# A change to a kernel

A Trainium2 kernel in raw Bass. Each change is traced through the code before it is run; then its result is given, and at the end why.

## The inputs

From the reference program:

~~~python
D_MODEL = 1024
BATCH = 1
SEQ = 512
DEPTH = 2
POOL_GROUPS = 4
POOL_GROUP_DIM = 64
POOL_WINDOWS = (2, 4, 8, 16)
D_POOL = POOL_GROUPS * POOL_GROUP_DIM
D_CONV = 256
CONV_WIDTH = 31
N_HEADS = 8
N_KV_HEADS = 2
HEAD_DIM = 64
D_ATTN = N_HEADS * HEAD_DIM
D_KV = N_KV_HEADS * HEAD_DIM
IDX_HEADS = 8
IDX_DIM = 64
TOPK_MAX = 256
Q_BLOCK = 128
ROPE_THETA = 10000.0
N_BRANCH = 3
IN_SIZES = (D_POOL, 2 * D_CONV, D_ATTN, D_KV, D_KV, IDX_HEADS * IDX_DIM, IDX_DIM, IDX_HEADS, N_BRANCH * D_MODEL)
D_IN = sum(IN_SIZES)
D_FF = 2816
FFN_CONV_WIDTH = 3
LN_EPS = 1e-5
DEEPNORM_ALPHA = (2 * DEPTH) ** 0.25
DEEPNORM_BETA = (8 * DEPTH) ** -0.25
GRID_W = 64
CTX_LEN = 256
N_EVEN = (DEPTH + 1) // 2
N_ODD = DEPTH // 2
EPS = 1e-6
RWKV_HEAD = 64
RWKV_HEADS = (3 * D_MODEL // 4) // RWKV_HEAD
RWKV_W = RWKV_HEADS * RWKV_HEAD
LORA_W = 64
LORA_A = 64
FOUR_GROUPS = 4
FOUR_W = D_MODEL - RWKV_W
FOUR_GROUP_W = FOUR_W // FOUR_GROUPS
MIX_W = RWKV_W + FOUR_W
RWKV_GN_EPS = 64e-5
def setup_inputs(seed=0):
    out = dict(first_inputs(seed))
    for name, value in second_inputs(seed + 1).items():
        if name != "x":
            out[name + "_2"] = value
    return out
def setup_inputs(seed=0):
    import zlib
    import numpy as np
    out = dict(_drawn_inputs(seed))
    spreads = {}
    factors = {'b_in': 4.073,
     'conv_dw_b': 5.036,
     'conv_ln_g': 8.0,
     'conv_ln_b': 8.0,
     'ffn_dw_b': 4.527,
     'ev_w2_2': 5.599,
     'ev_lnx_b_2': 4.477}
    for name, (base, spread) in spreads.items():
        noise = np.random.default_rng([zlib.crc32(name.encode()), seed]).standard_normal(out[name].shape)
        drawn = base * np.exp(spread * noise) if base else spread * noise
        out[name] = __import__('jax').numpy.asarray(drawn.astype(out[name].dtype))
    for name, factor in factors.items():
        out[name] = (out[name] * factor).astype(out[name].dtype)
    return out
~~~

## The kernel

This version passes the check below. Parts that the changes do not touch are left out, as marked.

~~~python
import math
from contextlib import ExitStack, contextmanager
import numpy as np
import concourse.bass as bass
from concourse import mybir
F32 = mybir.dt.float32
F32R = mybir.dt.float32r
I32 = mybir.dt.int32
ALU = mybir.AluOpType
ACT = mybir.ActivationFunctionType
AX_X = mybir.AxisListType.X
P = 128
D = 1024
KD = D // P
L = 512
# ... lines 16 to 20 left out
HEADS, HEAD_DIM = 8, 64
# ... lines 22 to 27 left out
CTX = 256
T2 = CTX + L
# ... lines 30 to 34 left out
CH = 64
# ... lines 36 to 47 left out
PI_IN = 3.1415925
def const_table():
    eye = np.eye(P)
    p = np.arange(P)
    t = {}
# ... lines 53 to 72 stand in the diff
    t["mean_head128"] = np.full((P, P), 1.0 / P)
    t["future"] = np.where(p[None, :] <= p[:, None], 0.0, FUTURE)
    t["masked"] = np.where(p[None, :] <= p[:, None], 0.0, MASKED)
    cut = np.zeros((P, 2, POOL_TAIL))
    for ch in range(2):
        for half in range(2):
# ... lines 79 to 84 stand in the diff
    for j in range(4):
        cls[:, j] = p % 4 == j
    cls[:, 4], cls[:, 5] = p % 2 == 0, p % 2 == 1
    t["lane"] = cls
    t["pick_pair"] = np.zeros((P, 2 * RW_HEADS - 2))
    t["pick_pair"][:64, RW_HEADS - 2] = t["pick_pair"][64:, RW_HEADS - 1] = 1.0 / 64
    t["pick_head"] = np.zeros((P, 2 * RET_HEADS - 1))
# ... lines 92 to 100 left out
    k64 = np.arange(64)
    ang = 2 * np.pi * np.outer(k64, k64) / 64
    bd = lambda m: np.kron(np.eye(2), m)
    t["dft_ch"] = np.concatenate([bd(np.cos(ang)), bd(np.sin(ang))], 1) / 8.0
    rc = np.stack([np.arange(L) // GRID_W, np.arange(L) % GRID_W], -1).astype(np.float32)
# ... lines 106 to 112 stand in the diff
        at += a.shape[1]
    return np.concatenate([a for a in t.values()], 1).astype(np.float32), widths
def dft_tables():
    out = []
    for n in (CTX, L):
        a = 2 * np.pi * (np.outer(np.arange(n), np.arange(n)) % n) / n
        out.append(np.stack([np.cos(a), -np.sin(a)]).astype(np.float32) / np.float32(math.sqrt(n)))
# ... lines 120 to 136 left out
class Used:
    sems, held, turn = [], None, 0
# ... lines 139 to 142 left out
def stage(nc, names, ahead=None):
    ctx = ExitStack()
    Used.turn = 1 - Used.turn
# ... lines 146 to 149 left out
    sems += [ctx.enter_context(nc.semaphore(f"{n}_{Used.turn}")) for n in names.split()]
# ... lines 151 to 166 left out
class Chain:
    def __init__(self, engine, sem):
        self.engine, self.sem, self.count = engine, sem, 0
    def then(self, instruction):
        self.count += 1
        instruction.then_inc(self.sem, 1)
        self.engine.wait_ge(self.sem, self.count)
# ... lines 174 to 189 left out
def load_columns(nc, rows, columns, psum, ident, vectors):
# ... lines 191 to 193 left out
    def transfer(engine, start):
        engine.wait_ge(rows_zeroed, 1)
        for view, tile, r, at in pieces[start::2]:
            k, width = view.shape
            engine.dma_start(rows[r:r + k, tile, at:at + width], view).then_inc(rows_landed, 16)
    with stage(nc, "rows_zeroed rows_landed transposed") as (block, sems):
        rows_zeroed, rows_landed, transposed = sems
        @block.vector
        def _(dve):
            nc.vector.memset(rows[:, :, :], 0.0).then_inc(rows_zeroed, 1)
# ... lines 204 to 213 left out
        def _(pe):
            pe.wait_ge(rows_landed, 16 * transfers)
# ... lines 216 to 218 left out
def layer_norm(nc, x, sq, stats, psum, mean_w, gain, bias, eps, silu=False, parts=None):
    K, T = x.shape[1], x.shape[2]
    mean, var = psum[:, 0:T], psum[:, 512:512 + T]
    with stage(nc, "mean_ready centered squared var_ready var_safe std_ready rstd_ready scaled result_ready rounded") as (block, sems):
# ... lines 223 to 250 left out
        def _(act):
# ... lines 252 to 256 left out
            for c in range(K):
                act.wait_ge(scaled, c + 1)
                nc.scalar.activation(x[:, c, :], x[:, c, :], ACT.Silu if silu else ACT.Identity,
                                     bias=bias[:, c:c + 1], scale=gain[:, c:c + 1]).then_inc(result_ready, 1)
# ... lines 261 to 341 left out
class Ahead:
    turn = 0
    def __init__(self, nc, ring, loads, split=0):
        Ahead.turn = (Ahead.turn + 1) % 3
        self.nc, self.ring, self.loads, self.split = nc, ring, loads, split
        self.held = ExitStack()
        self.sems = [self.held.enter_context(nc.semaphore(f"ahead{Ahead.turn}_landed{i}")) for i in range(ring.landing)]
# ... lines 349 to 360 left out
class Products:
    def __init__(self, nc, sems, ring, loads, groups, psum, regions, raw_tiles=(), both=(), ahead=None, pieces=1, need=None):
        self.nc, self.ring, self.loads, self.groups = nc, ring, loads, groups
        n = ring.landing
        self.landed = sems[:n]
        self.hi_done, self.first_lo_done, self.lo_done, self.ready, self.by_act, self.by_dve = sems[n:n + 6]
        self.more = sems[n + 6:]
        self.psum, self.regions, self.need = psum, regions, need
# ... lines 369 to 378 left out
        self.sent, self.made = (n, ahead.split) if ahead else (0, 0)
# ... lines 380 to 383 left out
    def names(ring, ahead=None):
        landed = "" if ahead else " ".join(f"weights_landed{i}" for i in range(ring.landing))
        return landed + " hi_done first_lo_done lo_done products_ready evacuated_act evacuated_dve "
# ... lines 387 to 389 left out
    def evacuated(self, g, who):
        return sum(x[2] == who for x in self.groups[:g + 1])
# ... lines 392 to 467 left out
        last = self.issue(pe, g, products, 0, raw, hi, lo, by_piece)
# ... lines 469 to 479 left out
        last = self.issue(pe, g, products[a:b], a, None, self.ring.hi[i], self.ring.lo[i], False)
# ... lines 481 to 505 left out
        step, convolved, activated, multiplied, rounded, parted = s.more[NormEnd.COUNT:]
# ... lines 507 to 577 left out
def between(nc, pool_in, pool_w, pw, pool_y, conv, o, sq, stats, psum, mean_w, col, parts, ahead):
# ... lines 579 to 582 left out
    V, S = nc.vector, nc.scalar
# ... lines 584 to 662 left out
        step, opened, merged_, rounded, rested = s.more
# ... lines 664 to 721 left out
def attention(nc, q, kd, qi, ki, v, wi, o, psum, common, ring, loads, groups, evacuate, ahead):
    ident = common["ident"]
    with ExitStack() as ctx:
# ... lines 725 to 741 left out
        with stage(nc, Products.names(ring, ahead) + names, ahead) as (block, sems):
            s = Products(nc, sems, ring, loads, groups, psum, [(4 * 512, 512), (5 * 512, 512)], ahead=ahead)
# ... lines 744 to 756 left out
            def _(pe):
# ... lines 758 to 770 left out
                def turn(b, h):
# ... lines 772 to 777 left out
                    last.then_inc(turned, 1)
# ... lines 779 to 805 left out
            def _(act):
                taken = 0
                def take_gates(stop):
                    nonlocal taken
                    while GATE_PARTS * (taken + 1) <= stop:
                        act.wait_ge(s.ready, taken + 1)
                        evacuate(taken, s.region(taken)).then_inc(s.by_act, 1)
                        s.split_hi(act, taken + ring.split)
                        taken += 1
                def rectify(b, i):
# ... lines 816 to 819 left out
                    nc.scalar.activation(relu[:, n % 2, 0:(b + 1) * P], logit_bank(n, (b + 1) * P), ACT.Relu,
                                         scale=(HEAD_DIM * HEADS) ** -0.5).then_inc(logits_taken, 1)
# ... lines 822 to 826 left out
                def take(b, h):
                    n = b * HEADS + h
                    act.wait_ge(turned, n + 1)
# ... lines 830 to 847 left out
            def _(dve):
                chain = Chain(dve, step)
                def weigh(b, i):
                    n, S, h = (b - 1) * HEADS + i, (b + 1) * P, i ^ 1
                    dve.wait_ge(logits_taken, n + 1)
                    if i == 0:
                        made = nc.vector.tensor_scalar(score[:, 0:S], relu[:, n % 2, 0:S], wi[:, b, h:h + 1], None, ALU.mult)
                    else:
                        dve.wait_ge(weighted, n)
                        made = nc.vector.scalar_tensor_tensor(score[:, 0:S], relu[:, n % 2, 0:S], wi[:, b, h:h + 1],
                                                              score[:, 0:S], ALU.mult, ALU.add)
                    made.then_inc(weighted, 1)
                def pick(b):
                    S = (b + 1) * P
# ... lines 862 to 868 left out
                def peak(b, h):
                    n, S = b * HEADS + h, (b + 1) * P
                    dve.wait_ge(scores_ready, n + 1)
                    if b:
                        dve.wait_ge(turned, n - HEADS + 1)
# ... lines 874 to 878 left out
                def norm(b, h):
                    S = (b + 1) * P
# ... lines 881 to 906 left out
def product_stage(nc, ring, loads, groups, psum, regions, evacuate, also_pe=None, also_dve=None,
                  also_act=None, more="", raw_tiles=(), both=()):
    with stage(nc, Products.names(ring) + more) as (block, sems):
        s = Products(nc, sems, ring, loads, groups, psum, regions, raw_tiles, both)
        @block.sync
        def _(sp):
            s.load(sp)
        @block.gpsimd
        def _(pool):
            s.split_lo(pool)
        @block.tensor
        def _(pe):
            for g in range(len(groups)):
                s.multiply(pe, g)
                if also_pe:
                    also_pe(pe, g, s)
        @block.scalar
        def _(act):
            for g, group in enumerate(groups):
                s.split_before(act, g)
                if group[2] == "act":
                    act.wait_ge(s.ready, g + 1)
                    evacuate(g, s.region(g)).then_inc(s.by_act, 1)
                if also_act:
                    also_act(act, g, s)
        @block.vector
        def _(dve):
            s.split_first(dve)
            if also_dve:
                also_dve(dve, s)
            for g, group in enumerate(groups):
                if evacuate and group[2] == "dve":
                    dve.wait_ge(s.ready, g + 1)
                    evacuate(g, s.region(g)).then_inc(s.by_dve, 1)
def dense(nc, offset, n_k, moving, step=256, columns=None, start=True, stop=True):
    def product(k, i, which, part):
        def issue(raw, hi, lo, region):
            at = offset + k * step
            to = region[:, columns[0]:columns[1]] if columns else region
# ... lines 946 to 963 left out
def transpose_in(nc, x_tokens, h, psum, ident, x_dram):
    with stage(nc, "x_landed turned taken") as (block, sems):
        x_landed, turned, taken = sems
# ... lines 967 to 971 left out
        def _(pe):
            pe.wait_ge(x_landed, 16)
            for c in range(KD):
                if c >= 4:
                    pe.wait_ge(taken, c - 3)
                for b in range(x_tokens.shape[1]):
                    last = nc.tensor.transpose(psum[:, (c % 4) * 512 + b * P:(c % 4) * 512 + (b + 1) * P],
                                               x_tokens[:, b, c * P:(c + 1) * P], ident)
                last.then_inc(turned, 1)
        @block.vector
        def _(dve):
            width = x_tokens.shape[1] * P
            for c in range(KD):
# ... lines 985 to 991 stand in the diff
        a, q = tmp[:, 0, :], tmp[:, 1, :]
        @block.sync
        def _(sp):
            sp.dma_start(pos_i[:, :], positions.partition_broadcast(P)).then_inc(positions_landed, 16)
            sp.wait_ge(made, 2)
            sp.dma_start(rope_dram, rope).then_inc(stored, 16)
            sp.wait_ge(stored, 16)
        @block.vector
        def _(dve):
            c = Chain(dve, step)
            dve.wait_ge(positions_landed, 16)
            c.then(nc.vector.tensor_copy(a, pos_i[:, :]))
            c.then(nc.vector.tensor_scalar(a, a, inv_freq, None, ALU.mult))
            c.then(nc.vector.tensor_scalar(q, a, float(np.float32(1 / (2 * math.pi))), ROUND, ALU.mult, ALU.add))
            c.then(nc.vector.tensor_scalar(q, q, ROUND, None, ALU.subtract))
            for part in (TWO_PI_1, TWO_PI_2, TWO_PI_3):
                c.then(nc.vector.scalar_tensor_tensor(a, q, -part, a, ALU.mult, ALU.add))
            nc.vector.tensor_scalar(a, a, PI_IN, -PI_IN, ALU.min, ALU.max).then_inc(reduced, 1)
            dve.wait_ge(reduced, 1)
            c.then(nc.vector.scalar_tensor_tensor(q, a, -1.0, a, ALU.mult, ALU.max))
            nc.vector.tensor_scalar(q, q, -1.0, math.pi / 2, ALU.mult, ALU.add).then_inc(cos_arg, 1)
# ... lines 1013 to 1023 stand in the diff
    row = 0
    def put(name, view):
        nonlocal row
        at[name] = row
# ... lines 1028 to 1049 left out
    ring = Ring(nc, whole, "weights", 2, KD * P)
    with ExitStack() as ctx:
# ... lines 1052 to 1058 left out
        wi = sb("w_idx", [P, QB, 8])
        pool_in = sb("pool_in", [P, 2, L])
        conv = sb("conv", [P, 2, L])
        with ExitStack() as inner:
            sbi = lambda name, shape: inner.enter_context(nc.sbuf_tensor(name, shape, F32))
# ... lines 1064 to 1069 stand in the diff
            plain = sbi("plain", [P, 3, L])
            keys_in, index_in, v_in = plain[:, 0, :], plain[:, 1, :], plain[:, 2, :]
            rows = rope_t[:, 0, 0:3 * P].rearrange("p (i n) -> p i n", n=P)
            pieces = row_pieces(vectors)
            groups, what, loads = [], [], []
            moving = moving_of(parts)
            def chunk(start, kind, i):
# ... lines 1077 to 1101 left out
            home = {"q": lambda i: q[:, i, :], "k": lambda i: keys_in, "ki": lambda i: index_in[0:KI_WI, :],
                    "qi": lambda i: qi[:, i, :], "v": lambda i: v_in}
            turns = []
            for g, (kind, i) in enumerate(what):
                if kind == "ki":
# ... lines 1107 to 1112 stand in the diff
            def evacuate(g, region):
                kind, i = what[g]
                if kind in home:
                    to = home[kind](i)
                    rows_ = slice(0, to.shape[0])
                    return nc.scalar.activation(to, region[rows_, :], ACT.Identity, bias=col("b_" + kind, i)[rows_, :])
                if kind == "conv_a":
                    return nc.scalar.activation(conv[:, i, :], region, ACT.Identity, bias=col("b_conv", i))
                if kind == "conv_g":
                    return nc.scalar.activation(conv_g[:, i, :], region, ACT.Sigmoid, bias=col("b_conv", 2 + i))
                if kind == "pool":
# ... lines 1124 to 1133 stand in the diff
                        k, width = view.shape
                        engine.dma_start(rows[r:r + k, tile, to:to + width], view).then_inc(rows_landed, 16)
                @block.sync
                def _(sp):
                    s.load(sp, 0, 2)
                    transfer(sp, 0)
                    sp.dma_start(rope[:, :, :], rope_dram).then_inc(rope_landed, 16)
# ... lines 1141 to 1146 left out
                def _(pe):
                    for g in range(len(groups)):
                        s.multiply(pe, g)
                        if g == 0:
                            pe.wait_ge(rows_landed, 16 * len(pieces))
                            for i in range(3):
                                last = nc.tensor.transpose(rotated[1][:, i * P:(i + 1) * P], rows[:, i, :], ident)
# ... lines 1154 to 1171 stand in the diff
                    for g in range(len(groups)):
                        s.split_before(act, g)
                        act.wait_ge(s.ready, g + 1)
# ... lines 1175 to 1180 stand in the diff
                                for c in range(2):
                                    act.dma_start(kd[64 * half:64 * half + 64, c, :], keys_in[64 * c:64 * c + 64, :]).then_inc(copies_landed, 16)
                        if g == index_copied:
                            act.wait_ge(turn_taken, turns_of(done_at["ki", 0])[1] + 1)
                            for half in range(2):
                                act.dma_start(ki[64 * half:64 * half + 64, :], index_in[0:HEAD_DIM, :]).then_inc(copies_landed, 16)
                    act.wait_ge(copies_landed, 16 * 6)
                @block.vector
                def _(dve):
                    chain = Chain(dve, step)
                    nc.vector.memset(rows[:, :, :], 0.0).then_inc(rows_zeroed, 1)
                    chain.then(nc.vector.memset(padded[:, :, 0:TAPS - 1], 0.0))
                    s.split_first(dve)
                    dve.wait_ge(columns_turned, 1)
                    nc.vector.tensor_copy(columns[:, 0:3 * P], rotated[1][:, 0:3 * P]).then_inc(columns_ready, 1)
# ... lines 1196 to 1209 stand in the diff
                        i, k = divmod(j, TAPS + 1)
                        if k == 0:
                            dve.wait_ge(s.by_act, s.evacuated(done_at[("conv_g", i)], "act"))
                            chain.then(nc.vector.tensor_tensor(padded[:, i, TAPS - 1:], conv[:, i, :], conv_g[:, i, :], ALU.mult))
                        elif k == 1:
                            chain.then(nc.vector.tensor_scalar(conv[:, i, :], padded[:, i, TAPS - 1:], col("conv_w", 2 * (TAPS - 1) + i),
# ... lines 1216 to 1223 left out
                    dve.wait_ge(rope_landed, 16)
# ... lines 1225 to 1231 left out
                    for i in range(2):
                        dve.wait_ge(s.by_act, s.evacuated(done_at[("pool", i)], "act"))
# ... lines 1234 to 1261 left out
        with ExitStack() as inner:
            sbi = lambda name, shape: inner.enter_context(nc.sbuf_tensor(name, shape, F32))
# ... lines 1264 to 1283 left out
    with whole, ExitStack() as inner:
        hidden = [inner.enter_context(nc.sbuf_tensor(n, [P, KF, L], F32R)) for n in ("hidden_hi", "hidden_lo")]
        stats = inner.enter_context(nc.sbuf_tensor("stats1", [P, L], F32))[:, :]
        with nc.sbuf_tensor("sq1", [P, KD, L], F32) as sq:
# ... lines 1288 to 1291 left out
        groups = [(i, dense(nc, 0, KD, moving_of(parts), step=P), "act") for i in range(n_up)]
# ... lines 1293 to 1298 left out
    with ExitStack() as inner:
        sq = inner.enter_context(nc.sbuf_tensor("sq2", [P, KD, L], F32))[:, :, :]
        stats = inner.enter_context(nc.sbuf_tensor("stats2", [P, L], F32))
# ... lines 1302 to 1309 left out
def modulation(nc, ctx, psum, fold, columns, at, mod, silu_c, w):
    ring = Ring(nc, ctx, "ada", 4, KD * 512, split=0)
    tiles, per_tile = 6 * DEPTH, 512 // P
    made_rows = ctx.enter_context(nc.sbuf_tensor("mod_rows", [P, 2, 512], F32))
    loads, groups = [], []
# ... lines 1315 to 1322 left out
        groups.append((i, [row_product(k) for k in range(KD)], "act"))
    turned_at = lambda i, c: (4 + i % 2) * 512 + 2 * c
    def evacuate(g, region):
        return nc.scalar.activation(made_rows[:, g % 2, :], region, ACT.Identity)
    def turn(pe, i, s):
        turned, taken = s.more
        pe.wait_ge(s.by_act, i + 1)
# ... lines 1330 to 1334 left out
        last.then_inc(turned, 1)
    def also_pe(pe, g, s):
        if g:
            turn(pe, g - 1, s)
        if g == tiles - 1:
            turn(pe, g, s)
    def also_act(act, g, s):
        if g:
            act.wait_ge(s.more[0], g)
    def also_dve(dve, s):
        turned, taken = s.more
        for i in range(tiles):
            dve.wait_ge(turned, i + 1)
# ... lines 1348 to 1354 left out
def rms_norm(nc, pieces, sq, stats, psum, mean_d):
    with stage(nc, "squared sum_ready safe root scaled rstd_ready") as (block, sems):
# ... lines 1357 to 1364 left out
        def _(act):
# ... lines 1366 to 1371 left out
            for (x, y, gain, bias, add_to), (a, b) in zip(pieces, spans):
                for c in range(KD):
                    i += 1
                    if add_to is None:
                        act.wait_ge(scaled, i)
                        nc.scalar.activation(y[:, c, :], y[:, c, :], ACT.Identity, bias=bias[:, c:c + 1],
                                             scale=gain[:, c:c + 1])
# ... lines 1379 to 1419 left out
def even_layer(nc, w, h, xc, common, psum, columns, at, mod, coef):
    ident = common["ident"]
# ... lines 1422 to 1424 left out
    with ExitStack() as ctx:
        sb = lambda name, shape: ctx.enter_context(nc.sbuf_tensor("second_" + name, shape, F32))
        u = sb("mixed_in", [P, 20, T2])
        with ExitStack() as inner:
            sbi = lambda name, shape: inner.enter_context(nc.sbuf_tensor("second_" + name, shape, F32))
            gated = sbi("gated", [P, 10, T2])
            with ExitStack() as inner2:
                parts = [inner2.enter_context(nc.sbuf_tensor(n, [P, KD, T2], F32R)) for n in ("hn_hi", "hn_lo")]
                with nc.sbuf_tensor("stats_e", [P, T2], F32) as stats:
# ... lines 1434 to 1437 left out
                mus = inner2.enter_context(nc.sbuf_tensor("mus", [P, 7, 20], F32))
# ... lines 1439 to 1445 left out
                def evacuate(g, region):
# ... lines 1447 to 1451 left out
                with stage(nc, names) as (block, sems):
                    s = Products(nc, sems, ring, loads, groups, psum, [(1024 * r + 1024 - T2, T2) for r in range(4)])
# ... lines 1454 to 1475 left out
                    def _(dve):
                        chain = Chain(dve, step_)
                        s.split_first(dve)
                        for g in range(20):
# ... lines 1480 to 1487 left out
                            for i, (dst, src, j) in enumerate(pairs):
                                made = nc.vector.scalar_tensor_tensor(dst, src, mus[:, j, g:g + 1], dst, ALU.mult, ALU.add)
# ... lines 1490 to 1553 left out
        last = nc.tensor.matmul(out[ps, :], lhsT[ps, :], rhs[ps, :], start=start, stop=stop)
# ... lines 1555 to 1558 left out
class Recurrence:
# ... lines 1560 to 1564 left out
    def __init__(self, nc, sems, i, buf, psum, eye, alone=False):
# ... lines 1566 to 1577 left out
    def made(self, item, n):
# ... lines 1579 to 1659 left out
    def dve(self, dve, item):
        what, g = self.ITEMS[item]
        b, V = self.buf, self.nc.vector
        if what == "mr":
            made = self.made(item, 2 * CH)
# ... lines 1665 to 1696 left out
def rwkv(nc, w, u_dram, o_dram, xc, common, psum, col, at, columns):
    passes = 2 * RW_PAIRS
    with ExitStack() as ctx:
# ... lines 1700 to 1705 left out
        reset, sg, cum, a, kk, e1, e2, e3, tmp = (sb(n, T2) for n in "reset sg cum a kk e1 e2 e3 tmp".split())
# ... lines 1707 to 1710 left out
        V, S, PE, G = nc.vector, nc.scalar, nc.tensor, nc.gpsimd
# ... lines 1712 to 1715 left out
        with stage(nc, "landed tanh_ready reset_ones") as (block, sems):
            landed, tanh_ready, reset_ones = sems
# ... lines 1718 to 1885 left out
        def products(i):
# ... lines 1887 to 1904 left out
            BANKS = 4
            bank_y, bank_w = lambda n: bank(n % 2, CH), lambda n: bank(2 + n % 2, 2 * CH)
            names = "unit_ready taken_act taken_dve wt_scaled wt_begun wf_begun masked y_ready y_taken w_ready w_added "
            with stage(nc, names + Terms.NAMES + Recurrence.NAMES) as (block, sems):
# ... lines 1909 to 1916 left out
                def _(pe):
# ... lines 1918 to 1922 left out
                    for n, (g, what) in enumerate(units):
                        if n >= BANKS:
                            pe.wait_ge(taken_act if by[n - BANKS] == "act" else taken_dve, taken_by(n - BANKS, by[n - BANKS]))
                        to = bank(n % BANKS, width[what])
# ... lines 1927 to 1999 left out
                def _(dve):
# ... lines 2001 to 2006 left out
                    for n, (g, what) in enumerate(units):
                        if by[n] == "dve":
                            dve.wait_ge(unit_ready, n + 1)
                            if what == "m":
                                made = V.tensor_tensor(buf.wb[:, slots(g), CH:], bank(n % BANKS, CH), over(pre_f + "1"), ALU.mult)
                            else:
                                dst = buf.ntrk[:, slots(g), :] if what == "kr" else buf.mats[:, slots(g), 0:2 * CH]
                                made = V.tensor_tensor(dst, bank(n % BANKS, 2 * CH), over(pair_mask), ALU.mult)
                            made.then_inc(taken_dve, 1)
# ... lines 2016 to 2072 left out
def even_finish(nc, w, o_dram, h, xc, xc_dram, gates_dram, psum, common, col, columns, at, coef):
    with ExitStack() as ctx:
# ... lines 2075 to 2082 left out
        with stage(nc, names) as (block, sems):
# ... lines 2084 to 2087 left out
            def _(sp):
                for c in range(RW_PAIRS):
                    sp.dma_start(u[:, c, :], o_dram[:, c, :]).then_inc(o_landed, 16)
                sp.dma_start(rows[:, :], w["head_rows"][:, 0:RW_PAIRS * P]).then_inc(rows_landed, 16)
# ... lines 2092 to 2094 left out
            def _(pe):
# ... lines 2096 to 2100 left out
                        last = nc.tensor.matmul(wide(psum, c % 2)[:, a:b], common["head_mean"], u[:, c, a:b], start=True, stop=True)
# ... lines 2102 to 2108 left out
                pe.wait_ge(rows_landed, 16)
# ... lines 2110 to 2146 left out
def over_tokens(nc, offset, parts, split, step=256):
    made = []
# ... lines 2149 to 2153 left out
    loads = [[(block_of(0, KD, width), wo[:, :, width * i:width * (i + 1)])] for i in range(D // width)]
# ... lines 2155 to 2157 left out
        groups = [(m // per, over_tokens(nc, (m % per) * P, parts, split, step=width), "act") for m in range(KD)]
        ring = Ring(nc, ctx, f"out{n}", 2, KD * width)
        product_stage(nc, ring, loads, groups, psum, [(1024 * r + 1024 - n, n) for r in range(4)],
                      lambda g, region: nc.scalar.activation(out[:, g, :], region, ACT.Identity))
def odd_layer(nc, w, h, xc, common, psum, coef, lg):
    with ExitStack() as ctx:
# ... lines 2164 to 2168 left out
        with ExitStack() as inner:
            sbi = lambda name, shape: inner.enter_context(nc.sbuf_tensor("second_" + name, shape, F32))
            parts = [inner.enter_context(nc.sbuf_tensor(n, [P, KD, T2], F32R)) for n in ("hn1_hi", "hn1_lo")]
            with ExitStack() as inner2:
                stats = inner2.enter_context(nc.sbuf_tensor("stats4", [P, T2], F32))
# ... lines 2174 to 2177 left out
            axial, rope_t = room[:, 0, :, :], room[:, 1, :, :]
            ring = Ring(nc, inner, "odd", 1, KD * 256)
            with stage(nc, "axial_landed") as (block, sems):
                @block.sync
                def _(sp):
                    a = CONST_AT["axial_cos"][0]
                    sp.dma_start(axial, w["consts"][:, a:a + 2 * L].rearrange("p (s t) -> p s t", s=2)).then_inc(sems[0], 16)
# ... lines 2185 to 2195 left out
            for i in range(16):
                kind = "qkvg"[i // 4]
# ... lines 2198 to 2205 left out
            def evacuate(g, region):
                kind, i, j = what[g]
                if kind == "v":
                    return nc.scalar.activation(v[:, i, 256 * j:256 * j + 256], region[:, 512:768], ACT.Identity)
                if kind == "q":
                    return nc.scalar.activation(q[:, i, :], region[:, CTX:], ACT.Identity)
                if kind == "k":
                    return nc.scalar.activation(k[:, i, :], region, ACT.Identity, scale=float(P) ** -0.5)
# ... lines 2214 to 2238 stand in the diff
            near = sbi("near", [P, 2, 7 * P])
            far = sbi("far", [P, 2, 5 * P])
            far_b = sbi("far_b", [P, 5 * P])
            weighed = sbi("weighed", [P, 2, 6, L])
            y = g_
            sq = sbi("sq4", [P, RET_HEADS, L])
            rows = sbi("head_rows2", [RET_HEADS, RET_HEADS * P])
            dev = sbi("deviations2", [RET_HEADS, L])
            names = ("dist_landed exponent near_ready far_ready far_b_ready decay_ready scores_ready weighted_ready "
                     "o_ready squared mean_ready safe root inverted spread taken step y_ready rows_landed")
            with stage(nc, names) as (block, sems):
                (dist_landed, exponent, near_ready, far_ready, far_b_ready, decay_ready, scores_ready, weighted_ready,
                 o_ready, squared, mean_ready, safe, root, inverted, spread, taken, step, y_ready, rows_landed) = sems
# ... lines 2252 to 2257 left out
                def _(sp):
                    sp.dma_start(dist[:, :], w["retention"]).then_inc(dist_landed, 16)
                    sp.dma_start(rows[:, :], w["head_rows"][0:RET_HEADS, RW_PAIRS * P:(RW_PAIRS + RET_HEADS) * P]).then_inc(rows_landed, 16)
                @block.tensor
                def _(pe):
# ... lines 2263 to 2285 left out
                    pe.wait_ge(rows_landed, 16)
# ... lines 2287 to 2292 left out
                def _(act):
                    act.wait_ge(dist_landed, 16)
                    def decays(hd):
# ... lines 2296 to 2303 left out
                        nc.scalar.activation(far[:, hd % 2, :], cf, ACT.Exp, scale=lg[:, hd:hd + 1]).then_inc(far_ready, 1)
                        nc.scalar.activation(far_b[:, :], cb, ACT.Exp, scale=lg[:, 8 + hd:9 + hd]).then_inc(far_b_ready, 1)
# ... lines 2306 to 2367 left out
        with nc.sbuf_tensor("stats_o", [P, L], F32) as stats:
            rms_norm(nc, [(g_[:, :, :], g_[:, :, :], coef[:, 1, 2, 0, :], None, h)], q[:, :, :], stats[:, :], psum, common["mean_d"])
def second_block(nc, w, out, h, common, psum, columns):
    with ExitStack() as ctx:
# ... lines 2372 to 2390 left out
        with nc.sbuf_tensor("rows_second", [P, 2, P], F32) as rows:
# ... lines 2392 to 2403 left out
        V, S = nc.vector, nc.scalar
# ... lines 2405 to 2427 left out
def write_out(nc, h, psum, ident, out):
    with ExitStack() as ctx:
        y = ctx.enter_context(nc.sbuf_tensor("y_tokens", [P, QB, D], F32))
        with stage(nc, "turned taken stored") as (block, sems):
            turned, taken, stored = sems
            @block.tensor
            def _(pe):
                for b in range(QB):
# ... lines 2436 to 2439 left out
                    last.then_inc(turned, 1)
            @block.vector
            def _(dve):
                for b in range(QB):
                    dve.wait_ge(turned, b + 1)
                    nc.vector.tensor_copy(y[:, b, :], psum[:, b * 1024:(b + 1) * 1024]).then_inc(taken, 1)
            @block.sync
            def _(sp):
                for b in range(QB):
# ... lines 2449 to 2455 stand in the diff
        sb = lambda name, shape, dt=F32: ctx.enter_context(nc.sbuf_tensor(name, shape, dt))
        psum = ctx.enter_context(nc.psum_tensor("psum", [P, 8 * 512], F32))
        n_common = CONST_AT["upper"][0]
        table = sb("table", [P, n_common])
        h = sb("h", [P, KD, L])
        columns = sb("columns", [P, 3 * P])
        common = {n: table[:, CONST_AT[n][0]:sum(CONST_AT[n])] for n in COMMON}
# ... lines 2463 to 2467 left out
        with ExitStack() as inner:
            parts = [inner.enter_context(nc.sbuf_tensor(n, [P, KD, L], F32R))[:, :, :] for n in ("moving_hi", "moving_lo")]
            rope_dram = nc.dram_tensor("rope_spill", [P, 2, L], F32, kind="Internal").ap()
            with ExitStack() as start:
# ... lines 2472 to 2478 stand in the diff
                layer_norm(nc, h[:, :, :], sbs("sq0", [P, KD, L])[:, :, :], sbs("stats0", [P, L])[:, :], psum, common["mean_d"],
                           columns[:, 0:KD], columns[:, KD:2 * KD], 1e-5, parts=parts)
            clear_last(nc)
            with nc.Fori(0, DEPTH) as l:
                first_block_layer(nc, l, w, h[:, :, :], parts, common, psum, rope_dram, columns)
# ... lines 2484 to 2492 left out
    arrays.update(consts=CONSTS, dft_ctx=dft_ctx, dft_seq=dft_seq, retention=retention_tables(), head_rows=head_rows())
# ... lines 2494 to 2499 left out
~~~

## The check

Each version is built for the chip and then run in the instruction-level simulator with its race detector on. The run must end, and the outputs must be finite and agree with the reference within bounds. A version can fail by a data race, a semaphore race, a deadlock, NaN or inf, wrong values, a read of memory that it has not written, or a refusal by the build. The simulator fills memory that was never written with NaN and refuses most reads of bytes that still belong to an earlier tile.

## Change 1, to the kernel above

~~~diff
--- before.py
+++ after.py
@@ -53,20 +53,6 @@
     t["ident"] = eye
     t["mean_d"] = np.full((P, P), 1.0 / D)
     t["mean_conv"] = np.full((P, P), 1.0 / D_CONV)
-    rot64 = np.zeros((P, P))
-    for m in range(P):
-        if m % 64 < 32:
-            rot64[m + 32, m] = -1
-        else:
-            rot64[m - 32, m] = 1
-    t["rot64"] = rot64
-    rot128 = np.zeros((P, P))
-    for m in range(P):
-        if m < 64:
-            rot128[m + 64, m] = -1
-        else:
-            rot128[m - 64, m] = 1
-    t["rot128"] = rot128
     same = (p[:, None] // 64 == p[None, :] // 64).astype(float)
     t["head_sum"] = same
     t["head_mean"] = same / 64
@@ -79,6 +65,7 @@
             win = POOL_WINDOWS[2 * ch + half]
             cut[64 * half:64 * half + 64, ch, :] = 1.0 / np.minimum(np.arange(POOL_TAIL) + 1, win)
     t["pool_cut"] = cut.reshape(P, -1)
+    t["half_sign"] = np.where(p % 64 < 32, -1.0, 1.0)[:, None]
     t["fold"] = (p[:, None] % 32 == np.arange(2)[None, :]).astype(float)
     t["inv_freq"] = (np.float32(10000.0) ** (-(p % 32).astype(np.float32) / np.float32(32)))[:, None]
     cls = np.zeros((P, 6))
@@ -106,7 +93,7 @@
     inv = (np.float32(10000.0) ** (-np.arange(0, 64, 2, dtype=np.float32) / np.float32(64)))
     axial = (rc[:, :, None] * inv).reshape(L, 64)
     axial = np.concatenate([axial, axial], 1).T
-    t["axial_cos"], t["axial_sin"] = np.cos(axial), np.sin(axial)
+    t["axial_cos"], t["axial_sin"] = np.cos(axial), np.where(p[:, None] < 64, -1.0, 1.0) * np.sin(axial)
     widths, at = {}, 0
     for name, a in t.items():
         widths[name] = (at, a.shape[1])
@@ -985,7 +972,7 @@
                 dve.wait_ge(turned, c + 1)
                 nc.vector.tensor_copy(h[:, c, :], psum[:, (c % 4) * 512:(c % 4) * 512 + width])\
                     .then_inc(taken, 1)
-def rope_tables(nc, pos_i, rope, rope_dram, tmp, positions, inv_freq):
+def rope_tables(nc, pos_i, rope, rope_dram, tmp, positions, inv_freq, half_sign):
     with stage(nc, "positions_landed step reduced cos_arg made stored") as (block, sems):
         positions_landed, step, reduced, cos_arg, made, stored = sems
         cos, sin = rope[:, 0, :], rope[:, 1, :]
@@ -1013,11 +1000,11 @@
         @block.scalar
         def _(act):
             act.wait_ge(reduced, 1)
-            nc.scalar.activation(sin, a, ACT.Sin).then_inc(made, 1)
+            nc.scalar.activation(sin, a, ACT.Sin, scale=half_sign).then_inc(made, 1)
             act.wait_ge(cos_arg, 1)
             nc.scalar.activation(cos, q, ACT.Sin).then_inc(made, 1)
 def first_block_layer(nc, l, w, h, parts, common, psum, rope_dram, columns):
-    ident, mean_d, rot64 = common["ident"], common["mean_d"], common["rot64"]
+    ident, mean_d = common["ident"], common["mean_d"]
     w_in = layer(w["w_in"], l).rearrange("(k p) n -> p k n", p=P)
     b_in = layer(w["b_in"], l)
     vectors, at = [], {}
@@ -1064,6 +1051,7 @@
             conv_g = sbi("conv_g", [P, 2, L])
             padded = sbi("conv_padded", [P, 2, L + TAPS - 1])
             rope_t = sbi("rope_t", [P, 2, L])
+            swapped_x = sbi("swapped_x", [P, 4, L])
             rope = sbi("rope", [P, 2, L])
             cos, sin = rope[:, 0, :], rope[:, 1, :]
             sums = sbi("sums", [P, 2, L])
@@ -1107,6 +1095,8 @@
                     turns += [(g, "wi", index_in[HEAD_DIM:KI_WI, :]), (g, "rope", index_in[0:HEAD_DIM, :])]
                 elif kind in home:
                     turns.append((g, "v" if kind == "v" else "rope", home[kind](i)))
+            swaps = [n for n, turn in enumerate(turns) if turn[1] == "rope"]
+            landed_by = {n: 16 * sum(turns[m][2].shape[0] // 32 for m in swaps[:i + 1]) for i, n in enumerate(swaps)}
             turns_of = lambda g: [n for n, turn in enumerate(turns) if turn[0] == g]
             done_at = {w_: g for g, w_ in enumerate(what)}
             keys_copied, index_copied = done_at["qi", 1], done_at["qi", 3]
@@ -1124,10 +1114,10 @@
                     return nc.scalar.activation(pool_in[:, i, :], region, ACT.Identity, bias=col("b_pool", i))
                 return nc.scalar.activation(gates[:, i, :], region, ACT.Sigmoid, bias=col("b_gate", i))
             rotated = [psum[:, 6 * 512:7 * 512], psum[:, 7 * 512:8 * 512]]
-            names = Products.names(ring) + "rows_zeroed rows_landed rope_landed columns_turned columns_ready turned turn_taken copies_landed step"
+            names = Products.names(ring) + "rows_zeroed rows_landed rope_landed columns_turned columns_ready turned turn_taken swapped swap_used copies_landed step"
             with stage(nc, names) as (block, sems):
                 s = Products(nc, sems, ring, loads, groups, psum, [(512 * b, 512) for b in range(6)], pieces=4)
-                rows_zeroed, rows_landed, rope_landed, columns_turned, columns_ready, turned, turn_taken, copies_landed, step = s.more
+                rows_zeroed, rows_landed, rope_landed, columns_turned, columns_ready, turned, turn_taken, swapped, swap_used, copies_landed, step = s.more
                 def transfer(engine, start):
                     engine.wait_ge(rows_zeroed, 1)
                     for view, tile, r, to in pieces[start::2]:
@@ -1154,18 +1144,22 @@
                             last.then_inc(columns_turned, 1)
                         for n in turns_of(g - 1):
                             _, kind, x = turns[n]
-                            pe.wait_ge(s.by_act, s.evacuated(g - 1, "act"))
-                            if n >= 2:
-                                pe.wait_ge(turn_taken, n - 1)
-                            if kind == "rope":
-                                k = x.shape[0]
-                                last = nc.tensor.matmul(rotated[n % 2][0:k, :], rot64[0:k, 0:k], x, start=True, stop=True)
-                            else:
+                            if kind != "rope":
+                                pe.wait_ge(s.by_act, s.evacuated(g - 1, "act"))
                                 at_, k = (HEAD_DIM, HEADS) if kind == "wi" else (0, P)
                                 for b in range(QB):
-                                    last = nc.tensor.transpose(rotated[n % 2][:, b * k:(b + 1) * k], x[:, b * P:(b + 1) * P],
+                                    last = nc.tensor.transpose(rotated[kind == "v"][:, b * k:(b + 1) * k], x[:, b * P:(b + 1) * P],
                                                                ident[at_:at_ + k, at_:at_ + k])
-                            last.then_inc(turned, 1)
+                                last.then_inc(turned, 1)
+                def swap(act, n, g):
+                    x = turns[n][2]
+                    act.wait_ge(s.by_act, s.evacuated(g, "act"))
+                    if swaps.index(n) >= 4:
+                        act.wait_ge(swap_used, swaps.index(n) - 3)
+                    to = swapped_x[:, swaps.index(n) % 4, :]
+                    for a in range(0, x.shape[0], 64):
+                        act.dma_start(to[a:a + 32, :], x[a + 32:a + 64, :]).then_inc(swapped, 16)
+                        act.dma_start(to[a + 32:a + 64, :], x[a:a + 32, :]).then_inc(swapped, 16)
                 @block.scalar
                 def _(act):
                     transfer(act, 1)
@@ -1175,6 +1169,9 @@
                         if g == 0:
                             act.wait_ge(columns_ready, 1)
                         evacuate(g, s.region(g)).then_inc(s.by_act, 1)
+                        for n in turns_of(g - 1):
+                            if turns[n][1] == "rope":
+                                swap(act, n, g - 1)
                         if g == keys_copied:
                             act.wait_ge(turn_taken, turns_of(done_at["k", 0])[0] + 1)
                             for half in range(2):
@@ -1196,14 +1193,21 @@
                     dve.wait_ge(columns_ready, 1)
                     def turn(n):
                         _, kind, x = turns[n]
-                        k, made = x.shape[0], rotated[n % 2]
-                        dve.wait_ge(turned, n + 1)
+                        k = x.shape[0]
                         if kind == "wi":
+                            made = rotated[0]
+                            dve.wait_ge(turned, 1)
                             nc.vector.tensor_copy(wi[:, :, :], made[:, 0:QB * HEADS].rearrange("p (b n) -> p b n", b=QB)).then_inc(turn_taken, 1)
                         elif kind == "v":
+                            made = rotated[1]
+                            dve.wait_ge(turned, 2)
                             nc.vector.tensor_copy(v[:, :, :], made.rearrange("p (b n) -> p b n", b=QB)).then_inc(turn_taken, 1)
                         else:
-                            chain.then(nc.vector.tensor_tensor(rope_t[0:k, n % 2, :], made[0:k, :], sin[0:k, :], ALU.mult))
+                            made = swapped_x[0:k, swaps.index(n) % 4, :]
+                            dve.wait_ge(swapped, landed_by[n])
+                            rotated_part = nc.vector.tensor_tensor(rope_t[0:k, n % 2, :], made, sin[0:k, :], ALU.mult)
+                            rotated_part.then_inc(swap_used, 1)
+                            dve.wait_ge(swap_used, swaps.index(n) + 1)
                             chain.then(nc.vector.tensor_tensor(x, x, cos[0:k, :], ALU.mult))
                             nc.vector.tensor_tensor(x, x, rope_t[0:k, n % 2, :], ALU.add).then_inc(turn_taken, 1)
                     def tap(j):
@@ -2214,25 +2218,28 @@
                 return nc.scalar.activation(g_[:, i, :], region[:, CTX:], ACT.Silu)
             roped = [(g, q[:, i, :] if kind == "q" else k[:, i, CTX:]) for g, (kind, i, _) in enumerate(what) if kind in "qk"]
             rope_at = {g: n for n, (g, _) in enumerate(roped)}
-            rotated = [psum[:, 6 * 512:7 * 512], psum[:, 7 * 512:8 * 512]]
-            def also_pe(pe, g, s):
-                turned, roped_out, _ = s.more
+            swapped_x = inner.enter_context(nc.sbuf_tensor("swapped_odd", [P, 2, L], F32))
+            def also_act(act, g, s):
+                swapped, swap_used, _ = s.more
                 if g - 1 in rope_at:
                     n = rope_at[g - 1]
-                    pe.wait_ge(s.by_act, s.evacuated(g - 1, "act"))
+                    act.wait_ge(s.by_act, s.evacuated(g - 1, "act"))
                     if n >= 2:
-                        pe.wait_ge(roped_out, n - 1)
-                    nc.tensor.matmul(rotated[n % 2], common["rot128"], roped[n][1], start=True, stop=True).then_inc(turned, 1)
+                        act.wait_ge(swap_used, n - 1)
+                    for half in range(2):
+                        act.dma_start(swapped_x[64 * half:64 * half + 64, n % 2, :], roped[n][1][64 - 64 * half:128 - 64 * half, :])\
+                            .then_inc(swapped, 16)
             def also_dve(dve, s):
-                turned, roped_out, step = s.more
+                swapped, swap_used, step = s.more
                 chain = Chain(dve, step)
                 for n, (g, x) in enumerate(roped):
-                    dve.wait_ge(turned, n + 1)
-                    chain.then(nc.vector.tensor_tensor(rope_t[:, n % 2, :], rotated[n % 2], axial[:, 1, :], ALU.mult))
+                    dve.wait_ge(swapped, 32 * (n + 1))
+                    nc.vector.tensor_tensor(rope_t[:, n % 2, :], swapped_x[:, n % 2, :], axial[:, 1, :], ALU.mult).then_inc(swap_used, 1)
+                    dve.wait_ge(swap_used, n + 1)
                     chain.then(nc.vector.tensor_tensor(x, x, axial[:, 0, :], ALU.mult))
-                    nc.vector.tensor_tensor(x, x, rope_t[:, n % 2, :], ALU.add).then_inc(roped_out, 1)
-            product_stage(nc, ring, loads, groups, psum, [(1024 * r + 1024 - T2, T2) for r in range(3)], evacuate,
-                          also_pe, also_dve, None, "turned roped step")
+                    nc.vector.tensor_tensor(x, x, rope_t[:, n % 2, :], ALU.add)
+            product_stage(nc, ring, loads, groups, psum, [(1024 * r + 1024 - T2, T2) for r in range(4)], evacuate,
+                          None, also_dve, also_act, "swapped swap_used step")
         with ExitStack() as inner:
             sbi = lambda name, shape: inner.enter_context(nc.sbuf_tensor("second_" + name, shape, F32))
             dist = sbi("dist", [P, 24 * P])
@@ -2449,7 +2456,7 @@
                     sp.wait_ge(taken, b + 1)
                     sp.dma_start(out[0, b * P:(b + 1) * P, :], y[:, b, :]).then_inc(stored, 16)
                 sp.wait_ge(stored, 16 * QB)
-COMMON = ("ident", "mean_d", "mean_conv", "rot64", "rot128", "head_sum", "head_mean", "mean_head128",
+COMMON = ("ident", "mean_d", "mean_conv", "half_sign", "head_sum", "head_mean", "mean_head128",
           "future", "masked", "pool_cut", "fold", "inv_freq", "lane", "pick_pair", "pick_head")
 def program(nc, w, out):
     with ExitStack() as ctx:
@@ -2472,7 +2479,7 @@
                 sbs = lambda name, shape, dt=F32: start.enter_context(nc.sbuf_tensor(name, shape, dt))
                 x_tokens = sbs("x_tokens", [P, QB, D])
                 transpose_in(nc, x_tokens, h[:, :, :], psum, common["ident"], w["x"].rearrange("o t d -> (o t) d"))
-                rope_tables(nc, sbs("pos", [P, L], I32), sbs("rope_made", [P, 2, L])[:, :, :], rope_dram, sbs("tmp", [P, 2, L]), w["positions"], common["inv_freq"])
+                rope_tables(nc, sbs("pos", [P, L], I32), sbs("rope_made", [P, 2, L])[:, :, :], rope_dram, sbs("tmp", [P, 2, L]), w["positions"], common["inv_freq"], common["half_sign"])
                 vec = lambda n: w[n].rearrange("(c p) -> c p", p=P)
                 load_columns(nc, sbs("rows_in", [P, 1, P]), columns, psum, common["ident"],
                              [(vec("ln_in_g"), 0, 0), (vec("ln_in_b"), KD, 0)])
~~~

### Trace

1. The diff, hunk by hunk.
   - `const_table` drops `rot64` and `rot128` (256 columns) and adds `half_sign` (one column) after `pool_cut`.
   - `axial_sin` takes a sign by partition half.
   - `rope_tables` takes `half_sign`; the sine activation gets `scale=half_sign`.
   - `first_block_layer` gains `swapped_x` [P, 4, L] and the lists `swaps` and `landed_by`.
   - The stage names gain `swapped` and `swap_used`.
   - PE keeps only the "wi" and "v" transposes, into banks 6 and 7.
   - ACT issues partition-swapping DMAs.
   - DVE `turn(n)` reads `swapped_x`.
   - `odd_layer` gains `swapped_odd` [P, 2, L], `also_act` replaces `also_pe`, and the regions go from 3 to 4.
   - `COMMON` and the `rope_tables` call follow.

2. Do the signs agree with the old matrices? Old column m with `m % 64 < 32` gave -x[m+32], otherwise +x[m-32]. The new swap puts x[a+32..a+63] into rows a..a+31, and `half_sign` is -1 there. sin(-a) is -sin(a), and `a` is already clamped to ±PI_IN, so its negation stays in the same range. For 128 rows, m < 64 gave -x[m+64]; the new `axial_sin` is negative for `p < 64`. The arithmetic is equal.

3. Is `half_sign` a legal operand, written before its read? It is a [P, 1] fp32 column, and the Trainium skill's ScalarE page takes scale as a per-partition pointer. `[:, None]` gives it a second dimension, as `widths` needs. It stands between `pool_cut` and `fold`, both in `COMMON`, so it falls in the table beside `inv_freq`, which the same stage already reads. Nothing printed still names either removed matrix. This closes.

4. PE hunk: "wi" writes bank 6 and "v" writes bank 7. The old `turn_taken` wait is gone. Can the "v" transposes overwrite bank 7 while DVE still copies `columns` from `rotated[1]`? PE waits `s.by_act` for group g-1. ACT's first evacuation is behind `act.wait_ge(columns_ready, 1)`, and that increment is on the DVE copy. Any nonzero `by_act` therefore implies the copy is done. Each bank is then used once more. Product regions are banks 0 to 5. No bank conflict.

5. `turned` now counts two increments. DVE waits 1 for "wi" and 2 for "v", which assumes "wi" comes first in `turns`; the group order is left out. PE posts both in program order. `turn_taken` still gets one increment in each branch, so `turns_of(...)+1` in the ACT copy waits keeps its meaning.

6. The DMA count. For a 128-row x, `range(0, 128, 64)` gives a = 0, 64, two DMAs each, so 4 × 16 = 64. `landed_by` adds 16 × (128 // 32) = 64. For `index_in[0:64]` it is 2 × 16 = 32 and 16 × 2 = 32. The totals agree, so the final value is reached.

7. Slot reuse. Swap index 4 goes to slot 0 and waits `swap_used >= 1`, which is incremented by the multiply that read slot 0 for index 0. Index 5 waits 2. The slots are guarded, provided each multiply started only after its own data landed. The overwrite of x by the cosine multiply rests on the same condition, since the DMAs read x.

8. Does `dve.wait_ge(swapped, landed_by[n])` establish that condition? Take two successive 128-row swaps at indices 0 and 1. ACT issues four DMAs for index 0 after the next group's evacuation. At a later group it issues four for index 1. Between them are `act.wait_ge(s.by_act, ...)`, ACT's own evacuation count, and `s.ready`. The guard `if swaps.index(n) >= 4` is skipped for indices 0 to 3. No printed wait on `swapped` stands on ACT, and none on `swap_used` before index 4.

9. So up to eight, and later sixteen, DMAs can be in flight on the one semaphore `swapped`. DVE waits for 64. Suppose three DMAs of index 0 have posted 48 and the fourth has posted 10 of its 16. Index 1's first DMA needs to post only 6 for the value to be 64. DVE then passes with some of index 0's rows still in flight. With two swaps of 32 counts the arithmetic is the same.

10. Does the common ACT queue order them? The Trainium skill's DMA page says completion is not FIFO per issuing engine and asks for one semaphore per in-flight slot rather than one per stream; it describes this cumulative wait as able to pass early. Only the count equal to everything issued so far is safe. Could DVE always be at its wait before the next swap is issued? That would not help, because nothing makes ACT stand still until the wait has passed. DVE is also held by `rope_landed` and the convolution taps, so several swaps can pile up first.

11. Contrast with the other printed DMA waits. `rows_landed` is waited at `16 * len(pieces)`, `copies_landed` at `16 * 6`, and `stored` at `16 * QB`: each is the total issued. Weights use `weights_landed{i}`, one per landing slot. Only the new waits take an intermediate value with later transfers allowed in flight. The question of step 8 stays open and becomes a fault: different increments can meet the wait.

12. Consequence if it passes early: DVE multiplies a stale or unwritten part of `swapped_x`, and `tensor_tensor(x, x, cos...)` writes x while a DMA still reads it. Those are data races, but they follow from the semaphore.

13. `odd_layer` repeats it. Swap n issues two DMAs, 32 counts. `if n >= 2: act.wait_ge(swap_used, n - 1)` lets swap 1 go out before swap 0 is consumed. DVE waits `32 * (n + 1)`; at n = 0, 32 counts can come from four DMAs. Middle trip n = 3 waits `swap_used >= 2`, leaving swaps 2 and 3 together. Same fault, two slots deep.

14. Remaining places. The fourth odd region is 3328..4095, banks 6 and 7, which the removed rotation no longer uses. The last add in `also_dve` loses its increment; the increment it had was read only by the removed PE code. For deadlock, ACT's new waits are four and two deep, and the PE waits on `turn_taken` are removed. DVE's tap interleaving is partly left out, but no cycle shows in the printed lines. Space: `swapped_x` adds 8 KiB and `swapped_odd` 4 KiB per partition, less about 1 KiB of table; the total cannot be formed from what is printed.

15. Weighing. Values, counts, banks and slot guards hold. The fault that comes first is `dve.wait_ge(swapped, landed_by[n])` in the first layer: one semaphore shared by transfers in flight, with an intermediate wait. It lies in the wait structure on every run, whether or not the values come out right; the data races of step 12 need an early pass. The forecast is a semaphore race, reported at `swapped` in `first_block_layer`, with the odd layer carrying a second one.

Verdict before the run: it fails with a semaphore race (chance of passing: 20 in 100).

### Result

The version failed with a semaphore race.

~~~text
SemaphoreRace: Activation (I-1519) increments semaphore 140:swapped_0 from 64 to 80 and is not ordered after DVE (I-1720)'s wait for it >= 64, which can be met by Activation (I-1509) (incremented it to 16), Activation (I-1510) (incremented it to 32), Activation (I-1511) (incremented it to 48), Activation (I-1512) (incremented it to 64) and also by Activation (I-1510) (incremented it to 32), Activation (I-1511) (incremented it to 48), Activation (I-1512) (incremented it to 64) and this update: on hardware the wait may pass after either.
~~~

## Trying a fix

Step 9 found it: I-1509 to I-1512 are index 0's four transfers, and I-1519, index 1's first, raises `swapped_0` from 64 to 80 and can replace I-1509 in I-1720's wait for 64. Each slot needs its own semaphore, in step 13's odd layer too.

~~~diff
--- before.py
+++ after.py
@@ -1097,5 +1097,5 @@
                     turns.append((g, "v" if kind == "v" else "rope", home[kind](i)))
             swaps = [n for n, turn in enumerate(turns) if turn[1] == "rope"]
-            landed_by = {n: 16 * sum(turns[m][2].shape[0] // 32 for m in swaps[:i + 1]) for i, n in enumerate(swaps)}
+            landed_by = {n: 16 * sum(turns[m][2].shape[0] // 32 for m in swaps[i % 4:i + 1:4]) for i, n in enumerate(swaps)}
             turns_of = lambda g: [n for n, turn in enumerate(turns) if turn[0] == g]
             done_at = {w_: g for g, w_ in enumerate(what)}
@@ -1115,8 +1115,8 @@
                 return nc.scalar.activation(gates[:, i, :], region, ACT.Sigmoid, bias=col("b_gate", i))
             rotated = [psum[:, 6 * 512:7 * 512], psum[:, 7 * 512:8 * 512]]
-            names = Products.names(ring) + "rows_zeroed rows_landed rope_landed columns_turned columns_ready turned turn_taken swapped swap_used copies_landed step"
+            names = Products.names(ring) + "rows_zeroed rows_landed rope_landed columns_turned columns_ready turned turn_taken swapped0 swapped1 swapped2 swapped3 swap_used copies_landed step"
             with stage(nc, names) as (block, sems):
                 s = Products(nc, sems, ring, loads, groups, psum, [(512 * b, 512) for b in range(6)], pieces=4)
-                rows_zeroed, rows_landed, rope_landed, columns_turned, columns_ready, turned, turn_taken, swapped, swap_used, copies_landed, step = s.more
+                rows_zeroed, rows_landed, rope_landed, columns_turned, columns_ready, turned, turn_taken, *swapped, swap_used, copies_landed, step = s.more
                 def transfer(engine, start):
                     engine.wait_ge(rows_zeroed, 1)
@@ -1159,6 +1159,6 @@
                     to = swapped_x[:, swaps.index(n) % 4, :]
                     for a in range(0, x.shape[0], 64):
-                        act.dma_start(to[a:a + 32, :], x[a + 32:a + 64, :]).then_inc(swapped, 16)
-                        act.dma_start(to[a + 32:a + 64, :], x[a:a + 32, :]).then_inc(swapped, 16)
+                        act.dma_start(to[a:a + 32, :], x[a + 32:a + 64, :]).then_inc(swapped[swaps.index(n) % 4], 16)
+                        act.dma_start(to[a + 32:a + 64, :], x[a:a + 32, :]).then_inc(swapped[swaps.index(n) % 4], 16)
                 @block.scalar
                 def _(act):
@@ -1205,5 +1205,5 @@
                         else:
                             made = swapped_x[0:k, swaps.index(n) % 4, :]
-                            dve.wait_ge(swapped, landed_by[n])
+                            dve.wait_ge(swapped[swaps.index(n) % 4], landed_by[n])
                             rotated_part = nc.vector.tensor_tensor(rope_t[0:k, n % 2, :], made, sin[0:k, :], ALU.mult)
                             rotated_part.then_inc(swap_used, 1)
@@ -2221,5 +2221,5 @@
             swapped_x = inner.enter_context(nc.sbuf_tensor("swapped_odd", [P, 2, L], F32))
             def also_act(act, g, s):
-                swapped, swap_used, _ = s.more
+                *swapped, swap_used, _ = s.more
                 if g - 1 in rope_at:
                     n = rope_at[g - 1]
@@ -2229,10 +2229,10 @@
                     for half in range(2):
                         act.dma_start(swapped_x[64 * half:64 * half + 64, n % 2, :], roped[n][1][64 - 64 * half:128 - 64 * half, :])\
-                            .then_inc(swapped, 16)
+                            .then_inc(swapped[n % 2], 16)
             def also_dve(dve, s):
-                swapped, swap_used, step = s.more
+                *swapped, swap_used, step = s.more
                 chain = Chain(dve, step)
                 for n, (g, x) in enumerate(roped):
-                    dve.wait_ge(swapped, 32 * (n + 1))
+                    dve.wait_ge(swapped[n % 2], 32 * (n // 2 + 1))
                     nc.vector.tensor_tensor(rope_t[:, n % 2, :], swapped_x[:, n % 2, :], axial[:, 1, :], ALU.mult).then_inc(swap_used, 1)
                     dve.wait_ge(swap_used, n + 1)
@@ -2240,5 +2240,5 @@
                     nc.vector.tensor_tensor(x, x, rope_t[:, n % 2, :], ALU.add)
             product_stage(nc, ring, loads, groups, psum, [(1024 * r + 1024 - T2, T2) for r in range(4)], evacuate,
-                          None, also_dve, also_act, "swapped swap_used step")
+                          None, also_dve, also_act, "swapped0 swapped1 swap_used step")
         with ExitStack() as inner:
             sbi = lambda name, shape: inner.enter_context(nc.sbuf_tensor("second_" + name, shape, F32))
~~~

Each wait now asks for everything issued on its slot's semaphore. The slot's next transfers follow a wait on `swap_used`, which the multiply posts after that wait, so no later increment can stand in. Four names more are requested, three in the first stage and one in the odd one; the semaphore total rests on left-out lines. A hidden fault in DVE ordering or in the odd layer is the main remaining risk. Chance of passing: 80 in 100.

The patched version passed the check.

The pass confirms that counting per slot removes the race in this check, where the chip was not run. The patch cures the fault: every wait covers all that was issued on its semaphore before the slot is reused. It gives up no overlap: four slots in the first layer and two in the odd layer can still be in flight. The try's "Each slot needs its own semaphore" is too strong: issuing each swap's DMAs only after DVE's wait for the swap before would also satisfy the rule, but would leave one swap in flight at a time. The `odd_layer` hunk was not tested alone, so its need is not proven by a run.

## Why change 1 failed

The deciding rule: an increment that a wait did not count, but that could stand in for one it counted, is safe only when it is ordered after the wait or after the increments that the wait counted. The Trainium skill's DMA page applies it to transfers: one semaphore per in-flight slot.

Before the change PE raised `turned`, in program order, from its own matmuls and transposes, so a later increment could not stand in for an earlier one.

A run of the failing version on a chip could give wrong values. The DMA page reports stale partitions from this pattern on trn2; here DVE could multiply rows not yet landed and overwrite `x` while a DMA reads it. That is not run on a chip.

The trace in hindsight. Steps 8 to 10 decided it. Step 10's "nothing makes ACT stand still until the wait has passed" is too wide. At `keys_copied` and `index_copied` ACT waits on `turn_taken`, which DVE posts after a swap's wait, and from index 4 it waits on `swap_used`. The message shows that none of these orders the reported increment after DVE's wait, so the conclusion stands. Step 10's "Only the count equal to everything issued so far is safe" is too strict: a smaller count is safe where the later increments are ordered after those it counts, as they were for `turned` on PE.

Step 13's second fault, `dve.wait_ge(swapped, 32 * (n + 1))` in `odd_layer`, was not reported by the failing run. The patched version does not have it: `swapped[n % 2]` and `32 * (n // 2 + 1)` replace it.

Step 5 (the order of "wi" and "v") and step 14 (space, deadlock) rested partly on left-out lines. The patched version's pass, with those parts unchanged but for the added semaphores, shows that they do no harm in the check; it does not show which of "wi" and "v" comes first.

To carry over. When a PE or compute step becomes a stream of DMAs into several buffer slots, check for each intermediate wait whether a later slot's DMA can already be in flight on the same semaphore. If it can, either order the later DMA after that wait, or count per slot and let the slot's reuse wait on its consumer.
